# A change to a kernel

A Trainium2 kernel in raw Bass. Each change is traced through the code before it is run; then its result is given, and at the end why.

## The inputs

From the reference program:

~~~python
D_MODEL = 1024
BATCH = 1
SEQ = 128
DEPTH = 1
DEC_BATCH = 1
DEC_SEQ = 256
PAST_LEN = 128
GRID_W = 64
D_MIX = D_MODEL
D_RNN = D_MIX // 2
D_FOURIER = D_MIX - D_RNN
RNN_HEADS = 8
RNN_HEAD_DIM = D_RNN // RNN_HEADS
CONV_W = 4
CONV_LEFT = 2
RG_C = 8.0
FOURIER_GROUPS = 4
FOURIER_GROUP_DIM = D_FOURIER // FOURIER_GROUPS
D_IN = 2 * D_RNN + D_FOURIER
N_GROUPS = 4
EXPERTS_PER_GROUP = 4
N_EXPERTS = N_GROUPS * EXPERTS_PER_GROUP
TOP_K = 2
D_EXPERT = D_MODEL // 2
ALPHA = (2.0 * DEPTH) ** 0.25
BETA = (8.0 * DEPTH) ** -0.25
LN_EPS = 1e-5
N_MOD = 6
kernel_name = "hybrid_rglru_fnet_hmoe_flow_step"
~~~

The reference program's inputs, by name, type and shape:

~~~text
x_prompt: float32 [1, 128, 1024]
x_sample: float32 [1, 256, 1024]
state_rglru: float32 [1, 1, 2, 512]
c: float32 [1, 1024]
c_ctx: float32 [1024]
ln_in_g: float32 [1024]
ln_in_b: float32 [1024]
w_ada: float32 [1, 1024, 6144]
b_ada: float32 [1, 6144]
w_in: float32 [1, 1024, 1536]
conv_w: float32 [1, 4, 512]
conv_b: float32 [1, 512]
rg_wa: float32 [1, 2, 8, 64, 64]
rg_ba: float32 [1, 2, 512]
rg_wi: float32 [1, 2, 8, 64, 64]
rg_bi: float32 [1, 2, 512]
rg_lam: float32 [1, 2, 512]
fn_w: float32 [1, 4, 128, 128]
fn_b: float32 [1, 512]
w_out: float32 [1, 1024, 1024]
ln1_g: float32 [1, 1024]
ln1_b: float32 [1, 1024]
router_g_w: float32 [1, 1024, 4]
router_g_b: float32 [1, 4]
router_e_w: float32 [1, 1024, 16]
router_e_b: float32 [1, 16]
ex_w_gate: float32 [1, 16, 1024, 512]
ex_w_up: float32 [1, 16, 1024, 512]
ex_w_down: float32 [1, 16, 512, 1024]
ln2_g: float32 [1, 1024]
ln2_b: float32 [1, 1024]
~~~

## The kernel

This version passes the check below. Parts that the changes do not touch are left out, as marked.

~~~python
from contextlib import ExitStack
import numpy as np
import concourse.bass as bass
from concourse import mybir
F32 = mybir.dt.float32
F32R = mybir.dt.float32r
BF16 = mybir.dt.bfloat16
I32 = mybir.dt.int32
ALU = mybir.AluOpType
ACT = mybir.ActivationFunctionType
AX = mybir.AxisListType
P = 128
D = 1024
KD = D // P
SEQ = 128
LAT = 256
TOK = SEQ + LAT
NT = TOK // P
DR = D // 2
CR = DR // P
FG = 4
NE = 16
NG = 4
EPG = NE // NG
# ... lines 25 to 27 left out
ALPHA = 2.0 ** 0.25
LN_EPS = 1e-5
W = SEQ + 3 + LAT + 1
# ... lines 31 to 33 left out
XW = W + 3
UNIT = 4096
# ... lines 36 to 38 left out
HALF = P // 2
CAP = P
PASSES = TOK // CAP
NSLOT = 2 * TOK
HS = NSLOT // 2
XCOL = NSLOT + CAP
NU = 3 * NE
LAST = NE - 1
G2_AT = NE - 3
C_ID = 0
# ... lines 49 to 55 stand in the diff
F_CH, F_CTX, F_LAT = 0, 256, 384
F_TRI = F_LAT + 2 * LAT
NDFT = F_TRI + 2 * P
A_C, A_CTX, A_BADA, A_LNG, A_LNB, A_CW, A_CB, A_L1G, A_L1B, NA = 0, 8, 16, 64, 72, 80, 96, 100, 108, 116
B_BA, B_BI, B_LAM, B_ST, B_FB, NB = 0, 8, 16, 24, 32, 36
SH1, SC1, G1, SH2, SC2, G2 = range(6)
def constants():
    c = np.zeros((P, NCONST), np.float32)
    c[:, C_ID:C_ID + P] = np.eye(P)
    c[:, C_IOTA:C_IOTA + NSLOT] = np.arange(NSLOT)
    c[:, C_COD16:C_COD16 + NE] = NE - np.arange(NE)
    c[:, C_COD4:C_COD4 + NG] = NG - np.arange(NG)
    c[:, C_ROW] = np.arange(P) % HALF
    for pb in range(PASSES):
        c[:, C_ROW + 1 + pb] = np.arange(P) + pb * CAP
# ... lines 71 to 76 stand in the diff
    f = np.zeros((P, NDFT), np.float32)
    co, si = dft(P)
    f[:, 0:P], f[:, P:2 * P] = co, si
    f[:, F_TRI:F_TRI + P] = np.triu(np.ones((P, P)), 1)
# ... lines 81 to 90 left out
def build(nc, t):
    ctx = ExitStack()
    with ctx:
        def sem(name):
            return ctx.enter_context(nc.semaphore(name))
        def at(name, off, shape, dt=F32):
            return nc.alloc_sbuf_tensor_at(name, shape, dt, offset=off)
        base = (nc._sbuf_addr_for_side("left") + 31) // 32 * 32
        RB = UNIT * 4
        ring = [at(f"ring{s}", base + s * RB, [P, UNIT]) for s in range(RING)]
        o = base + RING * RB
        xn = at("xn", o, [P, NT, D])
        o += NT * D * 4
        place = [o]
        def keep(name, shape, dt=F32):
            n = int(np.prod(shape[1:])) * (2 if dt == BF16 else 4)
            n = (n + 31) // 32 * 32
            place[0] += n
            return at(name, place[0] - n, shape, dt)
        cst = keep("cst", [P, NCONST])
        tri_ones = keep("tri_ones", [P, 2, P], BF16)
        marks16 = keep("marks16", [P, NT, NE], BF16)
        before16 = keep("before16", [P, NT, NE], BF16)
        modT = keep("modT", [P, 6 * KD, 2])
        mrow = keep("mrow", [P, 512])
        cols = keep("cols", [P, NA + NB])
        cond = keep("cond", [P, KD, 2])
        cond32 = keep("cond32", [P, KD, 32])
        cmod = keep("cmod", [P, 2, KD, 2])
        bga = keep("bga", [P, 16])
        spl = keep("spl", [P, 6, 8])
        stat = keep("stat", [P, NT, 16])
        stin = keep("stin", [P, 16])
        small = keep("small", [P, 8])
        pw = keep("pw", [P, 2, NT])
        wk = keep("wk", [P, 2, NT])
        comb = keep("comb", [P, NT, NE])
        totoff = keep("totoff", [P, 2, NE])
# ... lines 129 to 135 stand in the diff
        rt = keep("rt", [P, 8, NT, NE])
        rs = keep("rs", [P, 12, NT])
        seltmp = at("seltmp", router0, [P, TOK])
        A0 = place[0]
        tts3 = at("tts3", A0 + 6144, [P, NT, D])
        tts = [tts3[:, i, :] for i in range(NT)]
        h2T = at("h2T", A0 + 18432, [P, KD, TOK])
# ... lines 143 to 149 stand in the diff
        Prow = at("Prow", A0 + 9216, [P, 2, TOK])
        selA = at("selA", A0 + 26624, [P, 2, HS])
        xTa = at("xTa", A0 + 12288, [P, KD // 2, XCOL])
        xTb = at("xTb", rows0, [P, KD // 2, XCOL])
        assert 12288 + KD // 2 * XCOL * 4 <= 26624 and KD // 2 * XCOL * 4 <= 16384
        xs = [at("xs0", A0 + 26624, [P, KD, CAP]), at("xs1", A0 + 30720, [P, KD, CAP])]
        sg = at("sg", A0 + 34816, [P, FE])
        hid = at("hid", A0 + 36864, [P, FE])
        hTs = at("hTs", A0 + 38912, [P, KF, CAP])
        selT = [at("selT0", A0 + 40960, [P, TOK], F32R), at("selT1", A0 + 70016, [P, TOK], F32R)]
        y12 = at("y12", A0 + 43008, [P, NT, D])
        yh = at("yh", A0, [P, D], F32R)
        yl = at("yl", A0 + 4096, [P, D], F32R)
        yh2 = at("yh2", A0 + 30720, [P, D], F32R)
        yl2 = at("yl2", A0 + 34816, [P, D], F32R)
        gsum = at("gsum", A0 + 26624, [P, D])
        ring.append(at("ring6", rows0 + 4 * D * 4, [P, UNIT]))
        g2r = at("g2r", rows0 + 4 * D * 4, [P, 2, D])
        ln2 = at("ln2", rows0 + 6 * D * 4, [P, 2, D])
# ... lines 169 to 176 stand in the diff
        dft = at("dft", o, [P, NDFT]); o += NDFT * 4
        maps = at("maps", o, [P, 2, FG * P]); o += 2 * FG * P * 4
        fnw = at("fnw", o, [P, FG, P]); o += FG * P * 4
        hfb = at("hfb", o, [P, 2, W]); o += 2 * W * 4
        nyq = at("nyq", o, [P, FG, HALF + P]); o += FG * (HALF + P) * 4
        assert o <= end
        rows = at("rows", rows0, [P, 8, D])
        o = A0
        gtmp = at("gtmp", o, [P, 3, 4, W])
        pos = at("pos", o, [P, 2, D])
        o += max(3 * 4 * W * 4, 2 * D * 4)
        xc = at("xc", o, [P, CR, W]); o += CR * W * 4
        xpad = at("xpad", o, [P, CR, XW + 1])
        fold = at("fold", o, [P, FG, TOK]); o += CR * (XW + 1) * 4
        lnin = at("lnin", o, [P, 2, D])
        wbd = at("wbd", o, [P, 16, P]); o += 16 * P * 4
        assert o <= B0, (o, B0)
        yfs = at("yfs", B0, [P, CR, TOK])
        assert CR * TOK * 4 <= 6272
        rowA = at("rowA", B0 + 2 * RB, [P, P])
        rowB = at("rowB", B0 + 2 * RB + P * 4, [P, P])
        PS = ctx.enter_context(nc.psum_tensor("PS", [P, 8, 512], F32))
        s = {n: sem(n) for n in (
            "const_in iota_in rowA_in rowB_in lnin_in wbd_in smallw_in ln1_in ln2_in rtr_in cols_ps "
            "cols_sb cond_done zeroed ln_xhat xT_ps xT_sb mrow_sb modT_ps mod_sb h_done win_ps win_sb "
            "conv_done gate_ps gate_act rec_v mult_done q_done ta_done sq_done scan_done gelu_t gelu_th "
# ... lines 203 to 209 stand in the diff
            "g2_ps g2_sb fin_done "
            "out_done var_done root_done").split()}
        pos_in = [sem(f"pos_in{i}") for i in range(NT - 1)]
        x_in = [sem(f"x_in{i}") for i in range(NT)]
# ... lines 214 to 235 left out
        GATE_AFTER = {4: 0, 5: 2, 9: 4, 10: 6}
        ADA = [(SH1, 0), (SC1, 0), (SH1, 1), (SC1, 1), (G1, 0), (G1, 1), (SH2, 0), (SH2, 1), (SC2, 0), (SC2, 1),
               (G2, 0), (G2, 1)]
# ... lines 239 to 245 stand in the diff
            t["ex_w_down"][0].rearrange("e (k p) n -> p e k n", p=P),
        ]
        ring_base = [sum(1 for u in range(NP1) if (u + 1) % RING == k) if k < RING else 0 for k in range(SLOTS)]
        def unit(e, j):
            if j < 2:
                return j if e == 0 else 3 * e - 1 + j
            return min(3 * e + 4, NU - 1)
        order = sorted((unit(e, j), e, j) for e in range(NE) for j in range(3))
# ... lines 254 to 257 left out
        def used(eng, v):
            need(eng, "unit_used", v + 1)
        def tokens_of(eng, e):
            return eng.value_load(cnt[0:1, 1 + e:2 + e], min_val=0, max_val=TOK)
        def fork(eng, n, few, many):
            with eng.If(n > HALF):
                many()
            with eng.Else():
                few()
        def most_of(eng):
            return eng.value_load(cnt[0:1, 0:1], min_val=0, max_val=TOK)
        def overflow(eng, most, body):
            with eng.If(most > CAP):
                with eng.Fori(1, PASSES) as pb:
                    with eng.If(most > pb * CAP):
                        with eng.Fori(0, NE) as e:
                            body(pb * NE + e - NE, pb, e)
# ... lines 275 to 283 left out
        def _(sp):
            for i in range(NT):
                tokens = t["x_prompt"][0] if i == 0 else t["x_sample"][0, (i - 1) * P:i * P]
                sp.dma_start(xn[:, i, :], tokens).then_inc(x_in[i], 16)
                if i > 0:
                    sp.dma_start(pos[:, i - 1, :], t["pos"][(i - 1) * P:i * P]).then_inc(pos_in[i - 1], 16)
            for u, (src, c0) in enumerate(p1_units):
                if u >= RING:
                    sp.wait_ge(s["p1_used"], used_before.get(u, u + 1 - RING))
# ... lines 293 to 301 left out
                if u == 12:
                    sp.dma_start(cst[:, C_IOTA:], t["const"][:, C_IOTA:]).then_inc(s["iota_in"], 16)
            for v, e, j in order:
                if v < RING:
                    sp.wait_ge(s["p1_used"], NP1 + 1 - RING + v)
                elif v < SLOTS:
                    sp.wait_ge(s["x1_done"], NT)
# ... lines 309 to 316 left out
            def again(k, pb, e):
                sp.wait_ge(s["ov_acc"], k * NT + 1)
                for j in range(3):
                    sp.dma_start(unit3(ring[j], D if j == 2 else 512),
                                 experts[j][:, bass.ds(e, 1)].rearrange("p a k n -> p (a k) n")).then_inc(s["ov_in"], 16)
            overflow(sp, most, again)
            for i in range(NT):
                sp.wait_ge(s["fin_done"], i + 1)
                dst = t["y_prompt"][0] if i == 0 else t["y_sample"][0, (i - 1) * P:i * P]
                sp.dma_start(dst, y12[:, i, :]).then_inc(s["out_done"], 16)
            sp.wait_ge(s["out_done"], 16 * NT)
        @block.scalar
        def _(act):
            n_step = [0]
            def root(n):
                i = n % NT
                act.wait_ge(s["var_done"], n + 1)
                act.activation(stat[:, i, 13:14], stat[:, i, 13:14], ACT.Sqrt).then_inc(s["root_done"], 1)
            def link(ins):
                n_step[0] += 1
                ins.then_inc(s["act_step"], 1)
                act.wait_ge(s["act_step"], n_step[0])
            act.dma_start(rowA[0:NA, :], t["colsA"]).then_inc(s["rowA_in"], 16)
            act.dma_start(cst[:, 0:C_IOTA], t["const"][:, 0:C_IOTA]).then_inc(s["const_in"], 16)
# ... lines 341 to 348 left out
            def ada_rows(n):
                act.wait_ge(s["p1_used"], ADA_COUNT[n])
                need(act, "modT_ps", n)
                act.copy(mrow[:, :], PS[:, ABANK[n], :]).then_inc(s["mrow_sb"], 1)
            def x_cols(i):
                if i == 0:
                    act.wait_ge(s["zeroed"], 3)
                for hf in range(2):
                    act.wait_ge(s["xT_ps"], 2 * i + hf + 1)
                    act.copy(hT[:, 4 * hf:4 * hf + 4, TC[i]:TC[i] + P],
# ... lines 359 to 368 left out
            def gate(it):
# ... lines 370 to 379 left out
                link(act.activation(tr, PS[:, 4, 0:W], ACT.Tanh, bias=bga[:, 4 * d + c:4 * d + c + 1], scale=0.5))
                act.activation(q_, PS[:, 5, 0:W], ACT.Tanh, bias=bga[:, 8 + 4 * d + c:9 + 4 * d + c], scale=0.5)\
# ... lines 382 to 390 left out
            for w in range(12):
                if w in GATE_WITHIN:
                    gate(GATE_WITHIN[w])
                if w % 4 == 3:
                    act.wait_ge(s["p1_used"], 5 + w // 4)
# ... lines 396 to 398 left out
                src = PS[:, w % 4, 0:W]
                if w < 4:
                    act.copy(xpad[:, c, 2:2 + W], src).then_inc(s["win_sb"], 1)
                elif w < 8:
                    act.copy(xf[:, c, :], src).then_inc(s["win_sb"], 1)
                else:
                    act.copy(gr[:, c, :], src).then_inc(s["win_sb"], 1)
# ... lines 406 to 409 left out
                if w == 8:
                    act.wait_ge(s["maps_ps"], 1)
                    act.copy(maps[:, :, :], PS[:, 6:8, :]).then_inc(s["maps_sb"], 1)
            def z_copy(g):
# ... lines 414 to 416 left out
                act.copy(Z[:, g % 2, :], PS[:, 6 + g % 2, 0:TOK]).then_inc(s["z_sb"], 1)
# ... lines 418 to 423 left out
            act.copy(tri_ones[:, :, :], dft[:, F_TRI:].rearrange("p (a n) -> p a n", n=P)).then_inc(s["tri_done"], 1)
            ada_rows(4)
            act.wait_ge(s["gelu_t"], CR)
# ... lines 427 to 429 left out
            act.wait_ge(s["yr_done"], CR)
            for r in range(6):
                act.wait_ge(s["row_ps"], r + 1)
                act.copy(rows[:, r, :], PS[:, 6:8, :].rearrange("p a n -> p (a n)")).then_inc(s["row_sb"], 1)
                if r == 1:
                    root(NT)
                if r == 0:
                    for k, n in enumerate(("ln1_g", "ln1_b")):
                        act.dma_start(rows[:, 6 + k, :], t[n].partition_broadcast(P)).then_inc(s["ln1_in"], 16)
            def h2_copies(i):
                act.wait_ge(s["h2T_ps"], i + 1)
                act.copy(h2T[:, :, i * P:(i + 1) * P], PS[:, 2 * i:2 * i + 2, :].rearrange("p a (k n) -> p (a k) n", n=P))\
                    .then_inc(s["h2T_sb"], 1)
            def h2_high(i):
                act.wait_ge(s["h2_done"], i + 1)
# ... lines 445 to 463 stand in the diff
                dst = (xTa if k < KD // 2 else xTb)[:, k % (KD // 2), h * HS:(h + 1) * HS]
                act.copy(dst, PS[:, 4 + n % 4, 0:HS]).then_inc(s["disp_sb"], 1)
            act.wait_ge(s["route_done"], 1)
            for n in range(KD):
                if n == 0:
                    act.wait_ge(s["h2lo"], NT)
                    act.wait_ge(s["lg_ps"], 1)
                x_out(n)
# ... lines 472 to 496 stand in the diff
                fork(act, counts[e],
                     lambda: act.activation(sg[:, 0:FE // 2], PS[:, 0, 0:FE // 2], ACT.Tanh, scale=0.5)
                     .then_inc(s["sg_done"], 1),
                     lambda: act.activation(sg[:, :], PS[:, 0, :], ACT.Tanh, scale=0.5).then_inc(s["sg_done"], 1))
            def hid_out(e):
                act.wait_ge(s["ht_ps"], e + 1)
                if e:
                    used(act, unit(e - 1, 2))
                fork(act, counts[e],
                     lambda: act.copy(hTs[:, 0:2, :], PS[:, 2, 0:2 * P].rearrange("p (c n) -> p c n", n=P))
                     .then_inc(s["hts_done"], 1),
                     lambda: act.copy(hTs[:, :, :], PS[:, 2, :].rearrange("p (c n) -> p c n", n=P))
                     .then_inc(s["hts_done"], 1))
            def y_out(e):
                used(act, unit(e, 2))
                if e < LAST:
                    need(act, "c_ps", NT * e)
                need(act, "yl_done", e)
                if e == 0:
                    act.wait_ge(s["disp_sb"], 2 * KD)
                dst = y_parts(e)[0]
# ... lines 518 to 524 stand in the diff
                if n == 0:
                    used(act, unit(NE - 2, 0))
                act.wait_ge(s["g2_ps"], n + 1)
                act.copy(g2r[:, n // 2, (n % 2) * 512:(n % 2 + 1) * 512], PS[:, 7, :]).then_inc(s["g2_sb"], 1)
            for e in range(NE):
                if e + 1 < NE:
# ... lines 531 to 536 left out
                if e + 2 < NE:
                    x_in(e + 2)
# ... lines 539 to 544 left out
            def again(k, pb, e):
                off = act.value_load(cnt[0:1, bass.ds(pb * NE + e + 1 + NE, 1)], min_val=0, max_val=NSLOT)
                act.wait_ge(s["ov_acc"], k * NT + 1)
                act.copy(xs[0][:, 0:KD // 2, :], xTa[:, :, bass.ds(off, CAP)])
                act.copy(xs[0][:, KD // 2:, :], xTb[:, :, bass.ds(off, CAP)]).then_inc(s["ov_xs"], 1)
# ... lines 550 to 552 left out
                act.copy(hTs[:, :, :], PS[:, 2, :].rearrange("p (c n) -> p c n", n=P)).then_inc(s["ov_hts"], 1)
                act.wait_ge(s["ov_y"], k + 1)
                act.copy(yh[:, :], PS[:, 3:5, :].rearrange("p a n -> p (a n)")).then_inc(s["ov_yh"], 1)
# ... lines 556 to 559 left out
        def _(dve):
# ... lines 561 to 565 left out
            def link(ins):
                step(ins)
                dve.wait_ge(s["dve_step"], n_step[0])
            def norm_var(x, st):
                step(dve.bn_stats(st[:, 0:6], x[:, 0:512]))
                link(dve.bn_stats(st[:, 6:12], x[:, 512:1024]))
                link(dve.bn_aggr(st[:, 12:14], st[:, 0:12].rearrange("p (a b) -> p a b", b=6)))
                dve.tensor_scalar(st[:, 13:14], st[:, 13:14], LN_EPS, None, ALU.add).then_inc(s["var_done"], 1)
# ... lines 574 to 577 left out
            def norm_stats(x, st):
                norm_var(x, st)
# ... lines 580 to 591 left out
            for i in range(NT):
                dve.wait_ge(x_in[i], 16)
                if i > 0:
                    dve.wait_ge(pos_in[i - 1], 16)
                    link(dve.tensor_tensor(xn[:, i, :], xn[:, i, :], pos[:, i - 1, :], ALU.add))
                norm_stats(xn[:, i, :], stat[:, i, :])
                dve.tensor_scalar(xn[:, i, :], xn[:, i, :], stat[:, i, 12:13], stat[:, i, 13:14],
# ... lines 599 to 615 left out
            def mod_out(n):
                c0 = ADA[n][0] * KD + 4 * ADA[n][1]
                dve.wait_ge(s["modT_ps"], next(g for g in ADA_GROUPS if g > n))
                dve.tensor_tensor(modT[:, c0:c0 + 4, :], PS[:, 7, 2 * c0:2 * c0 + 8].rearrange("p (n s) -> p n s", s=2),
                                  cols[:, A_BADA + c0:A_BADA + c0 + 4].unsqueeze(2).broadcast_to([P, 4, 2]),
                                  ALU.add).then_inc(s["mod_sb"], 1)
            def modulate(hf):
                mod_out(2 * hf)
                mod_out(2 * hf + 1)
                dve.wait_ge(s["mod_sb"], 2 * hf + 2)
# ... lines 626 to 644 left out
            for c in range(CR):
                dve.wait_ge(s["win_sb"], c + 1)
                for k in range(4):
# ... lines 648 to 654 left out
                    else:
                        dve.scalar_tensor_tensor(out=xc[:, c, :], in0=xpad[:, c, k:k + W], scalar=cw,
                                                 in1=xc[:, c, :], op0=ALU.mult, op1=ALU.add).then_inc(s["conv_done"], 1)
            def folds():
                dve.wait_ge(s["win_sb"], 8)
                dve.wait_ge(s["conv_done"], CR)
                dve.wait_ge(s["zeroed"], 4)
                for n, (c0, m) in enumerate(SEG):
# ... lines 663 to 667 left out
                    step(dve.tensor_copy(nyq[:, :, n * HALF:n * HALF + 1], xf[:, :, c0 + h:c0 + h + 1]))
# ... lines 669 to 677 left out
            def fourier_out(g):
                dve.wait_ge(s["f_ps"], g + 1)
                dve.tensor_scalar(yfs[:, g, :], PS[:, g, 0:TOK], cols[:, NA + B_FB + g:NA + B_FB + g + 1], None,
# ... lines 681 to 720 left out
            dve.wait_ge(s["p1_used"], 7)
            dve.wait_ge(s["gelu_th"], 1)
            for c in range(CR):
# ... lines 724 to 730 left out
                if c == 1:
                    mod_out(4)
                    mod_out(5)
            for n in range(6, 10):
                mod_out(n)
            dve.wait_ge(s["mod_sb"], 10)
# ... lines 737 to 745 left out
            for i in range(NT):
                link(dve.tensor_tensor(xn[:, i, :], xn[:, i, :], lnin[:, 0, :], ALU.mult))
                step(dve.tensor_tensor(xn[:, i, :], xn[:, i, :], lnin[:, 1, :], ALU.add))
            dve.wait_ge(s["row_sb"], 2)
            dve.wait_ge(s["dve_step"], n_step[0])
            def low_part(i):
                dve.wait_ge(s["h2hi"], i + 1)
# ... lines 753 to 767 stand in the diff
                step(dve.scalar_tensor_tensor(out=m, in0=x, scalar=stat[:, i, 12:13], in1=rows[:, 2 + q, :],
                                              op0=ALU.subtract, op1=ALU.mult))
                norm_root(stat[:, i, :])
                dve.scalar_tensor_tensor(out=m, in0=m, scalar=stat[:, i, 13:14], in1=rows[:, 4 + q, :],
                                         op0=ALU.mult, op1=ALU.add).then_inc(s["h2_done"], 1)
                dve.tensor_scalar(x, x, stat[:, i, 12:13], stat[:, i, 13:14], ALU.subtract, ALU.mult)\
                    .then_inc(s["x1n"], 1)
            low_part(0)
            low_part(1)
            dve.wait_ge(s["lg_ps"], 1)
            dve.wait_ge(s["rtr_in"], 64)
            link(dve.tensor_tensor(lg[:, :, :], PS[:, 0, 0:NT * 20].rearrange("p (i n) -> p i n", n=20),
                                   rb[:, :].unsqueeze(1).broadcast_to([P, NT, 20]), ALU.add))
            gl, el = lg[:, :, 0:NG], lg[:, :, NG:]
            def wide(v, n):
                return v.unsqueeze(2).broadcast_to([P, NT, n])
            def first_max(x, n, code, oh, mx, tmp):
                link(dve.tensor_reduce(mx, x, AX.X, ALU.max))
                link(dve.tensor_tensor(tmp, x, wide(mx, n), ALU.is_equal))
                cd = cst[:, code:code + n].unsqueeze(1).broadcast_to([P, NT, n])
# ... lines 788 to 792 left out
            og, oh1, oh2, asg = rt[:, 0, :, 0:NG], rt[:, 1], rt[:, 2], marks16[:, :, :]
            first_max(gl, NG, C_COD4, og, rs[:, 0, :], rt[:, 4, :, 0:NG])
            link(dve.tensor_tensor(rt[:, 5, :, 0:NG], gl, wide(rs[:, 0, :], NG), ALU.subtract))
            marks = og.unsqueeze(3).broadcast_to([P, NT, NG, EPG])
# ... lines 797 to 801 left out
            first_max(rt[:, 7], NE, C_COD16, oh1, rs[:, 1, :], rt[:, 4])
            link(dve.scalar_tensor_tensor(out=rt[:, 7], in0=oh1, scalar=-2e30, in1=rt[:, 7], op0=ALU.mult, op1=ALU.add))
            first_max(rt[:, 7], NE, C_COD16, oh2, rs[:, 2, :], rt[:, 4])
# ... lines 805 to 807 left out
            link(dve.tensor_tensor_scan(rt[:, 3].rearrange("p i e -> p (i e)"), cst[:, C_SEG:C_SEG + NT * NE],
# ... lines 809 to 812 left out
            place_ps = PS[:, 1, 0:NT * NE].rearrange("p (i e) -> p i e", e=NE)
            step(dve.tensor_tensor(rt[:, 3], place_ps, oh1, ALU.mult))
            step(dve.tensor_tensor(rt[:, 4], place_ps, oh2, ALU.mult))
            step(dve.tensor_copy(totoff[:, :, :], PS[:, 1, NT * NE:(NT + 2) * NE].rearrange("p (a e) -> p a e", e=NE)))
            dve.wait_ge(s["dve_step"], n_step[0] - 1)
            step(dve.tensor_reduce(pw[:, 0, :], rt[:, 3], AX.X, ALU.add))
# ... lines 819 to 826 stand in the diff
                dve.tensor_scalar(selA[:, m % 2, :], cst[:, C_IOTA + h * HS:C_IOTA + (h + 1) * HS], pw[:, 0, i:i + 1],
                                  None, ALU.is_equal).then_inc(s["selA_done"], 1)
            def pick2(m):
                h, i = m // NT, m % NT
                dve.wait_ge(s["selA_done"], m + 1)
# ... lines 832 to 834 left out
                dve.scalar_tensor_tensor(out=sel[:, i, h * HS:(h + 1) * HS], in0=cst[:, C_IOTA + h * HS:C_IOTA + (h + 1) * HS],
                                         scalar=pw[:, 1, i:i + 1], in1=selA[:, m % 2, :], op0=ALU.is_equal, op1=ALU.add)\
                    .then_inc(s["sel_done"], 1)
            dve.wait_ge(s["iota_in"], 16)
            pick(0)
# ... lines 840 to 845 stand in the diff
            step(dve.tensor_copy(cnt[:, 0:1], small[:, 0:1]))
            step(dve.tensor_copy(cnt[:, 1:1 + NE], tot))
            for pb in range(PASSES):
                step(dve.tensor_scalar(cnt[:, 1 + NE + pb * NE:1 + NE + (pb + 1) * NE], off, float(pb * CAP),
                                       float(NSLOT), ALU.add, ALU.min))
            dve.wait_ge(s["dve_step"], n_step[0])
            dve.nop().then_inc(s["route_done"], 1)
            for q in range(1 + PASSES):
                row = cst[:, C_ROW + q:C_ROW + q + 1]
                link(dve.tensor_scalar(io[:, q, :], off, row, 1.0, ALU.add, ALU.add))
                link(dve.scalar_tensor_tensor(out=io[:, q, :], in0=tot, scalar=row, in1=io[:, q, :], op0=ALU.is_gt,
                                              op1=ALU.mult))
                dve.tensor_scalar(io[:, q, :], io[:, q, :], -1.0, None, ALU.add).then_inc(s["io_done"], 1)
            dve.wait_ge(s["pos_pool"], 2)
            link(dve.tensor_reduce(rs[:, 6, :], rt[:, 6, :, 0:NG], AX.X, ALU.add))
# ... lines 861 to 864 left out
            step(dve.tensor_tensor(rt[:, 3], oh1, wide(wk[:, 0, :], NE), ALU.mult))
            link(dve.tensor_tensor(rt[:, 4], oh2, wide(wk[:, 1, :], NE), ALU.mult))
            dve.tensor_tensor(comb[:, :, :], rt[:, 3], rt[:, 4], ALU.add).then_inc(s["comb_done"], 1)
            counts = {}
            def silu(e):
                counts[e] = tokens_of(dve, e)
                dve.wait_ge(s["sg_done"], e + 1)
                fork(dve, counts[e],
# ... lines 873 to 877 left out
            def hidden(e):
                used(dve, unit(e, 1))
                dve.wait_ge(s["silu_done"], e + 1)
                need(dve, "ht_ps", e)
                fork(dve, counts[e],
# ... lines 883 to 887 left out
            def choose(e):
                if e == 0:
                    dve.wait_ge(s["io_done"], 1 + PASSES)
                    dve.wait_ge(s["prow_sb"], 1)
                    dve.wait_ge(s["comb_done"], 1)
                    dve.wait_ge(s["disp_sb"], 2 * KD)
# ... lines 894 to 901 left out
                fork(dve, counts[e], lambda: rows_of(0), lambda: rows_of(1))
            def y_low(e):
                dve.wait_ge(s["yh_done"], e + 1)
                high, low = y_parts(e)
                fork(dve, counts[e],
# ... lines 907 to 920 left out
            def settle(i):
# ... lines 922 to 926 left out
                step(dve.scalar_tensor_tensor(out=m, in0=xn[:, i, :], scalar=ALPHA, in1=m, op0=ALU.mult, op1=ALU.add))
# ... lines 928 to 963 left out
            def again(k, pb, e):
# ... lines 965 to 971 left out
                row = io[:, bass.ds(pb + 1, 1), bass.ds(e, 1)].rearrange("p a b -> p (a b)")
# ... lines 973 to 979 left out
                for i in range(NT):
                    dve.wait_ge(s["ov_c"], k * NT + i + 1)
                    dve.wait_ge(s["ov_acc"], k * NT + i + 1)
                    dve.scalar_tensor_tensor(out=gsum[:, :], in0=PS[:, 5:7, :].rearrange("p a n -> p (a n)"),
                                             scalar=comb[:, i, bass.ds(e, 1)], in1=g2r[:, 1 if i else 0, :],
# ... lines 985 to 988 left out
            def spread(i):
                st, m = stat[:, i, :], y12[:, i, :]
# ... lines 991 to 997 left out
            norm_var(y12[:, 0, :], stat[:, 0, :])
            norm_var(y12[:, 1, :], stat[:, 1, :])
            spread(0)
            norm_var(y12[:, 2, :], stat[:, 2, :])
# ... lines 1002 to 1004 left out
        def _(pool):
            n_step = [0]
            def link(ins):
                n_step[0] += 1
                ins.then_inc(s["pool_step"], 1)
                pool.wait_ge(s["pool_step"], n_step[0])
# ... lines 1011 to 1013 left out
            pool.memset(xpad[:, :, 2 + W:XW], 0.0)
            pool.memset(hT[:, :, SEQ:SEQ + 3], 0.0)
            pool.memset(hT[:, :, W - 1:W], 0.0).then_inc(s["zeroed"], 1)
# ... lines 1017 to 1019 left out
                g = gtmp[:, 1, it % 4]
                link(pool.tensor_scalar(g, g, 1.0, None, ALU.add))
                pool.tensor_tensor(g, g, xc[:, it // 2, :], ALU.mult).then_inc(s["q_done"], 1)
# ... lines 1023 to 1037 stand in the diff
            pool.wait_ge(s["lg_ps"], 1)
# ... lines 1039 to 1044 stand in the diff
            pe.wait_ge(s["const_in"], 16)
            pe.wait_ge(s["rowA_in"], 16)
            pe.transpose(PS[:, 0, 0:NA], rowA[0:NA, :], cst[0:NA, C_ID:C_ID + NA])
            pe.wait_ge(s["rowB_in"], 16)
            pe.transpose(PS[:, 0, NA:NA + NB], rowB[0:NB, :], cst[0:NB, C_ID:C_ID + NB]).then_inc(s["cols_ps"], 1)
            def ada_sums(n, u):
# ... lines 1051 to 1058 left out
                for k in range(KD):
                    j = k % 4
                    mm = pe.matmul(PS[32 * j:32 * j + 32, ABANK[n], :], cond32[:, k, :], w[:, k, :],
                                   start=(k < 4), stop=(k >= 4))
                mm.then_inc(s["p1_used"], 1)
            def ada_cols(n):
                c0 = ADA[n][0] * KD + 4 * ADA[n][1]
                if n in ADA_GROUPS:
                    pe.wait_ge(s["mod_sb"], n)
                pe.wait_ge(s["mrow_sb"], n + 1)
                for q in range(4):
                    mm = pe.matmul(PS[:, 7, 2 * (c0 + q):2 * (c0 + q) + 2], mrow[:, q * P:(q + 1) * P],
                                   cst[:, C_SUM:C_SUM + 2], start=True, stop=True)
                mm.then_inc(s["modT_ps"], 1)
            pe.wait_ge(s["cond_done"], 6)
            def x_cols(i):
# ... lines 1075 to 1077 left out
                for k in range(KD):
                    mm = pe.transpose(PS[:, 2 * i + k // 4, (k % 4) * P:(k % 4 + 1) * P], xn[:, i, k * P:(k + 1) * P], ident)
# ... lines 1080 to 1088 left out
            def gate(it):
# ... lines 1090 to 1096 left out
                for gi in range(2):
                    mm = pe.matmul(PS[:, 4 + gi, 0:W], wbd[:, 8 * gi + 4 * d + c, :], xc[:, c, :],
                                   start=True, stop=True)
                mm.then_inc(s["gate_ps"], 1)
            def project(w, ks):
# ... lines 1102 to 1109 left out
                for k in ks:
                    if w == 0:
                        pe.wait_ge(s["h_done"], k + 1)
                    mm = pe.matmul(PS[:, w % 4, 0:W], wt[:, k, (w % 4) * P:(w % 4 + 1) * P], hT[:, k, :],
# ... lines 1114 to 1116 left out
                if ks[-1] == KD - 1:
                    mm.then_inc(s["p1_used" if w % 4 == 3 else "win_ps"], 1)
            def chan_maps():
                pe.wait_ge(s["smallw_in"], 32)
                pe.wait_ge(s["mod_sb"], 4)
# ... lines 1122 to 1126 left out
            def chan_dft(g):
# ... lines 1128 to 1134 left out
                pe.matmul(PS[0:HALF, b, 0:P], fold[:, g, 0:HALF], co, start=True, stop=True)
                pe.matmul(PS[HALF:P, b, 0:P], fold[:, g, HALF:P], si, start=True, stop=False)
                pe.matmul(PS[HALF:P, b, 0:P], nyq[:, g, 0:HALF], co, start=False, stop=True)
                pe.matmul(PS[:, b, P:2 * P], fold[:, g, P:2 * P], co, start=True, stop=True)
                pe.matmul(PS[:, b, 2 * P:3 * P], fold[:, g, 2 * P:3 * P], si, start=True, stop=False)
                pe.matmul(PS[:, b, 2 * P:3 * P], nyq[:, g, HALF:], co, start=False, stop=True).then_inc(s["z_ps"], 1)
            def pos_dft(g):
# ... lines 1142 to 1144 left out
                for m in range(2):
                    mm = pe.matmul(PS[:, g, SEQ:TOK], z[:, (1 + m) * P:(2 + m) * P],
# ... lines 1147 to 1176 left out
            def row(r, j, q):
                if r > 0:
                    pe.wait_ge(s["row_sb"], r)
                else:
                    pe.wait_ge(s["mod_sb"], 10)
# ... lines 1182 to 1190 left out
            for i in range(NT):
                for h in range(2):
                    if i == 0:
                        p1_loaded(pe, 13 + h)
                    for n, c in enumerate((4, 5, 6, 7, 0, 1, 2, 3)):
                        x = mixT[:, c, i * P:(i + 1) * P] if c < CR else yfs[:, c - CR, i * P:(i + 1) * P]
                        if h == 0 and i == 0 and c < CR:
# ... lines 1198 to 1200 left out
                        if n == KD - 1 and i == NT - 1:
                            mm.then_inc(s["p1_used"], 1)
# ... lines 1203 to 1205 left out
                            row(n_row, *row_order[n_row])
                            n_row += 1
            def h2_cols(i):
                pe.wait_ge(s["h2_done"], i + 1)
# ... lines 1210 to 1228 stand in the diff
            ada_sums(10, 15)
            ada_sums(11, 16)
            ada_cols(10)
            pe.wait_ge(s["tri_done"], 1)
            pe.wait_ge(s["assign_done"], 2)
            for i in range(NT + 2):
                for j in range(min(i, NT - 1) + 1):
                    mm = pe.matmul(PS[:, 1, NE * i:NE * (i + 1)], tri_ones[:, 0 if j == i else 1, :],
                                   (before16 if i == NT + 1 else marks16)[:, j, :],
                                   start=(j == 0), stop=(i >= NT and j == NT - 1))
                if i < NT:
                    for j in range(NT):
                        mm = pe.matmul(PS[:, 1, NE * i:NE * (i + 1)], tri_ones[:, 1, :], before16[:, j, :],
# ... lines 1242 to 1244 left out
            def dispatch(n):
                h, k = n // KD, n % KD
                if n >= 4:
                    pe.wait_ge(s["disp_sb"], n - 3)
                for i in range(NT):
                    if k == 0:
                        pe.wait_ge(s["sel_done"], h * NT + i + 1)
                    for part in (h2H, h2L):
                        mm = pe.matmul(PS[:, 4 + n % 4, 0:HS], part[:, i, k * P:(k + 1) * P],
                                       sel[:, i, h * HS:(h + 1) * HS], start=(i == 0 and part is h2H),
                                       stop=(i == NT - 1 and part is h2L))
# ... lines 1256 to 1263 stand in the diff
            for q in range(2):
                for i in range(NT):
                    mm = pe.matmul(PS[:, 2 + q, i * P:(i + 1) * P], pw[:, q, i:i + 1].broadcast_to([P, P]), ident,
                                   start=True, stop=True)
            mm.then_inc(s["prow_ps"], 1)
            for n in range(KD, 2 * KD):
                dispatch(n)
            counts = {}
            def project_in(e, j):
                v = unit(e, j)
                if j == 0:
                    counts[e] = tokens_of(pe, e)
                    need(pe, "silu_done", e)
                    pe.wait_ge(s["xs_ready"], e + 1)
# ... lines 1278 to 1280 left out
                w, x = weights(v), xs[e % 2]
                def few():
                    for k in range(KD):
                        for h in range(2):
                            mm = pe.matmul(PS[HALF * h:HALF * (h + 1), j, 0:FE // 2], x[:, k, 0:HALF],
                                           w[:, k, h * (FE // 2):(h + 1) * (FE // 2)], start=(k == 0), stop=(k == KD - 1))
                    mm.then_inc(s["unit_used"], 1)
                def many():
                    for k in range(KD):
                        mm = pe.matmul(PS[:, j, :], x[:, k, :], w[:, k, :], start=(k == 0), stop=(k == KD - 1))
                    mm.then_inc(s["unit_used"], 1)
                fork(pe, counts[e], few, many)
            def turn(e):
                pe.wait_ge(s["hid_done"], e + 1)
                need(pe, "hts_done", e)
                if e == 0:
                    pe.wait_ge(s["prow_sb"], 1)
# ... lines 1298 to 1301 left out
                fork(pe, counts[e], lambda: tiles(2), lambda: tiles(4))
            def project_out(e):
                v = unit(e, 2)
# ... lines 1305 to 1309 left out
                def few():
                    for f in range(KF):
                        x = hTs[:, f % 2, HALF * (f // 2):HALF * (f // 2 + 1)]
                        for h in range(2):
                            mm = pe.matmul(PS[HALF * h:HALF * (h + 1), 3, :], x, w[:, f, h * 512:(h + 1) * 512],
                                           start=(f == 0), stop=(f == KF - 1))
                    mm.then_inc(s["unit_used"], 1)
                def many():
                    for f in range(KF):
                        for h in range(2):
                            mm = pe.matmul(PS[:, 3 + h, :], hTs[:, f, :], w[:, f, h * 512:(h + 1) * 512],
                                           start=(f == 0), stop=(f == KF - 1))
                    mm.then_inc(s["unit_used"], 1)
                fork(pe, counts[e], few, many)
            def combine(e, i):
# ... lines 1325 to 1330 left out
                elif e == LAST - 1:
                    if i == 0:
                        pe.wait_ge(s["hid_done"], NE)
# ... lines 1334 to 1340 left out
                def few():
                    for q, part in enumerate(parts):
                        for h in range(2):
                            mm = pe.matmul(PS[:, b + h, :], m[HALF * h:HALF * (h + 1), i * P:(i + 1) * P],
                                           part[HALF * h:HALF * (h + 1), 0:512], start=(q == 0), stop=(q == 1))
                    mm.then_inc(s["c_ps"], 1)
                def many():
                    for q, part in enumerate(parts):
                        for h in range(2):
                            mm = pe.matmul(PS[:, b + h, :], m[:, i * P:(i + 1) * P], part[:, h * 512:(h + 1) * 512],
                                           start=(q == 0), stop=(q == 1))
                    mm.then_inc(s["c_ps"], 1)
                fork(pe, counts[e], few, many)
# ... lines 1354 to 1445 left out
~~~

## The check

Each version is built for the chip and then run in the instruction-level simulator with its race detector on. The run must end, and the outputs must be finite and agree with the reference within bounds. A version can fail by a data race, a semaphore race, a deadlock, NaN or inf, wrong values, a read of memory that it has not written, or a refusal by the build. The simulator fills memory that was never written with NaN and refuses most reads of bytes that still belong to an earlier tile.

## Change 1, to the kernel above

~~~diff
--- before.py
+++ after.py
@@ -49,7 +49,8 @@
 C_COD16 = 128
 C_COD4 = C_COD16 + 16
 C_SUM = C_COD4 + 4
-C_ROW = C_SUM + 2
+C_LG = C_SUM + 2
+C_ROW = C_LG + NG + NE
 C_SEG = C_ROW + 4
 C_IOTA = C_SEG + 3 * NE
 NCONST = C_IOTA + NSLOT
@@ -71,6 +72,8 @@
     c[:, C_SEG:C_SEG + 3 * NE] = (np.arange(3 * NE) % NE != 0)
     for q in range(2):
         c[q::32, C_SUM + q] = 1
+    for q in range(NG + NE):
+        c[q::32, C_LG + q] = 1
     def dft(n):
         a = 2 * np.pi * (np.outer(np.arange(n), np.arange(n)) % n) / n
         return np.cos(a) / np.sqrt(n), np.sin(a) / np.sqrt(n)
@@ -129,7 +132,7 @@
         io = keep("io", [P, 1 + PASSES, NE])
         cnt = keep("cnt", [P, 1 + NE + PASSES * NE], I32)
         strow = keep("strow", [P, P])
-        wr = keep("wr", [P, KD, NG + NE])
+        wr = keep("wr", [P, KD, 32])
         rb = keep("rb", [P, NG + NE])
         lg = keep("lg", [P, NT, NG + NE])
         router0 = place[0]
@@ -143,7 +146,7 @@
         h2H = at("h2H", A0 + 30720, [P, NT, D], F32R)
         h2L = at("h2L", A0 + 43008, [P, NT, D], F32R)
         B0 = A0 + 39296
-        rows0 = A0 + 55680
+        rows0 = A0 + 55296
         end = rows0 + 8 * D * 4
         assert end <= base + nc.sbuf_bytes_remaining
         sel = at("sel", A0, [P, NT, NSLOT], F32R)
@@ -169,8 +172,9 @@
         hT = at("hT", B0, [P, KD, W])
         mixT = at("mixT", B0 + 6272, [P, CR, TOK])
         rtmp = at("rtmp", B0 + KD * W * 4, [P, 2, W])
-        assert KD * W * 4 + 2 * W * 4 <= RB and 6272 + CR * TOK * 4 <= KD * W * 4 and B0 + RB == rows0
-        o = B0 + RB
+        assert KD * W * 4 + 2 * W * 4 <= RB and 6272 + CR * TOK * 4 <= KD * W * 4
+        assert B0 + KD * W * 4 + 2 * W * 4 <= rows0
+        o = rows0
         gr = at("gr", o, [P, CR, W]); o += CR * W * 4
         xf = at("xf", o, [P, FG, W]); o += FG * W * 4
         Z = at("Z", o, [P, 2, TOK]); o += 2 * TOK * 4
@@ -203,7 +207,7 @@
             "gelu_done yr_done maps_ps maps_sb fold_done z_ps z_sb f_ps yf_sb row_ps row_sb mix_ps x1n "
             "x1_done h2_done mod2_done h2hi h2lo h2T_ps h2T_sb lg_ps assign_done rank_ps route_done "
             "pos_pool p1_used state_done st_ps st_row st_out tri_done dve_step act_step pool_step "
-            "pw_done selA_done sel_done prow_ps prow_sb disp_ps disp_sb tail0 io_done comb_done "
+            "pw_done selA_done sel_done prow_ps prow_sb disp_ps disp_sb tail0 lgp_ps lgp_sb wr_zero io_done comb_done "
             "unit_used xs_ready sg_done silu_done hid_done ht_ps hts_done yh_done yl_done selA2 selT_done "
             "c_ps acc_done main_done ov_in ov_xs ov_g ov_u ov_sg ov_silu ov_hid ov_ht ov_hts ov_y ov_yh "
             "ov_yl ov_selA ov_sel ov_c ov_part ov_acc "
@@ -239,7 +243,7 @@
         ADA_GROUPS = [2, 4, 6, 10, 12]
         ADA_UNIT = [0, 1, 3, 4, 7, 8, 9, 10, 11, 12, 15, 16]
         ADA_COUNT = [1, 2, 3, 4, 8, 9, 10, 11, 12, 13, 16, 17]
-        ABANK = [6, 6, 4, 6] + [5, 4] * 3 + [6, 6]
+        ABANK = [6, 6, 4, 6] + [5, 4] * 3 + [3, 3]
         experts = [
             t["ex_w_gate"][0].rearrange("e (k p) n -> p e k n", p=P),
             t["ex_w_up"][0].rearrange("e (k p) n -> p e k n", p=P),
@@ -445,19 +449,47 @@
                 if i == 0:
                     act.wait_ge(s["p1_used"], 15)
                 act.copy(h2H[:, i, :], tts[i]).then_inc(s["h2hi"], 1)
+            def logit_copies(i):
+                act.wait_ge(s["lgp_ps"], i + 1)
+                act.copy(mrow[:, i * P:(i + 1) * P], PS[:, 6 + i % 2, i * P:(i + 1) * P]).then_inc(s["lgp_sb"], 1)
             root(NT + 1)
             h2_copies(0)
             h2_copies(1)
+            act.wait_ge(s["modT_ps"], 10)
+            logit_copies(0)
+            logit_copies(1)
             root(NT + 2)
             h2_high(0)
             h2_high(1)
             h2_copies(2)
+            logit_copies(2)
+            act.wait_ge(s["lg_ps"], 1)
             ada_rows(10)
             h2_high(2)
             ada_rows(11)
             act.wait_ge(s["assign_done"], 1)
             act.activation(rt[:, 6, :, 0:NG], rt[:, 5, :, 0:NG], ACT.Exp).then_inc(s["pos_pool"], 1)
             act.activation(rs[:, 5, :], rs[:, 4, :], ACT.Exp).then_inc(s["pos_pool"], 1)
+            counts = {}
+            def x_in(e):
+                n = counts[e] = tokens_of(act, e)
+                off = act.value_load(cnt[0:1, 1 + NE + e:2 + NE + e], min_val=0, max_val=NSLOT)
+                dst = xs[e % 2]
+                if e == 0:
+                    act.wait_ge(s["disp_sb"], KD)
+                    act.wait_ge(s["sel_done"], 2 * NT)
+                    act.wait_ge(s["tail0"], 1)
+                if e == 1:
+                    act.wait_ge(s["disp_sb"], 2 * KD)
+                if e >= 2:
+                    used(act, unit(e - 2, 1))
+                def few():
+                    act.copy(dst[:, 0:KD // 2, 0:HALF], xTa[:, :, bass.ds(off, HALF)])
+                    act.copy(dst[:, KD // 2:, 0:HALF], xTb[:, :, bass.ds(off, HALF)]).then_inc(s["xs_ready"], 1)
+                def many():
+                    act.copy(dst[:, 0:KD // 2, :], xTa[:, :, bass.ds(off, CAP)])
+                    act.copy(dst[:, KD // 2:, :], xTb[:, :, bass.ds(off, CAP)]).then_inc(s["xs_ready"], 1)
+                fork(act, n, few, many)
             def x_out(n):
                 h, k = n // KD, n % KD
                 act.wait_ge(s["disp_ps"], n + 1)
@@ -472,25 +504,9 @@
             act.wait_ge(s["prow_ps"], 1)
             act.copy(Prow[:, :, :], PS[:, 2:4, 0:TOK]).then_inc(s["prow_sb"], 1)
             for n in range(KD, 2 * KD):
+                if n == KD + 1:
+                    x_in(0)
                 x_out(n)
-            counts = {}
-            def x_in(e):
-                n = counts[e] = tokens_of(act, e)
-                off = act.value_load(cnt[0:1, 1 + NE + e:2 + NE + e], min_val=0, max_val=NSLOT)
-                dst = xs[e % 2]
-                if e == 0:
-                    act.wait_ge(s["disp_sb"], 2 * KD)
-                    act.wait_ge(s["sel_done"], 2 * NT)
-                    act.wait_ge(s["tail0"], 1)
-                if e >= 2:
-                    used(act, unit(e - 2, 1))
-                def few():
-                    act.copy(dst[:, 0:KD // 2, 0:HALF], xTa[:, :, bass.ds(off, HALF)])
-                    act.copy(dst[:, KD // 2:, 0:HALF], xTb[:, :, bass.ds(off, HALF)]).then_inc(s["xs_ready"], 1)
-                def many():
-                    act.copy(dst[:, 0:KD // 2, :], xTa[:, :, bass.ds(off, CAP)])
-                    act.copy(dst[:, KD // 2:, :], xTb[:, :, bass.ds(off, CAP)]).then_inc(s["xs_ready"], 1)
-                fork(act, n, few, many)
             def gate_tanh(e):
                 used(act, unit(e, 0))
                 need(act, "hid_done", e)
@@ -518,7 +534,6 @@
                 fork(act, counts[e],
                      lambda: act.copy(dst[:, 0:512], PS[:, 3, :]).then_inc(s["yh_done"], 1),
                      lambda: act.copy(dst[:, :], PS[:, 3:5, :].rearrange("p a n -> p (a n)")).then_inc(s["yh_done"], 1))
-            x_in(0)
             x_in(1)
             gate_tanh(0)
             def g2_copy(n):
@@ -753,15 +768,24 @@
                 dve.wait_ge(s["h2_done"], i + 1)
                 dve.tensor_tensor(h2L[:, i, :], tts[i], h2H[:, i, :].bitcast(F32), ALU.subtract).then_inc(s["h2lo"], 1)
             for i in range(NT):
+                x, m = xn[:, i, :], tts[i]
+                mixed = PS[:, 2 * i:2 * i + 2, :].rearrange("p a n -> p (a n)")
                 if i < NT - 1:
                     dve.wait_ge(s["mix_ps"], i + 1)
+                    link(dve.tensor_tensor(m, mixed, rows[:, 1 if i else 0, :], ALU.mult))
+                    link(dve.scalar_tensor_tensor(out=x, in0=x, scalar=ALPHA, in1=m, op0=ALU.mult, op1=ALU.add))
+                    norm_var(x, stat[:, i, :])
                 else:
-                    dve.wait_ge(s["p1_used"], 15)
-                x, m = xn[:, i, :], tts[i]
-                link(dve.tensor_tensor(m, PS[:, 2 * i:2 * i + 2, :].rearrange("p a n -> p (a n)"),
-                                       rows[:, 1 if i else 0, :], ALU.mult))
-                link(dve.scalar_tensor_tensor(out=x, in0=x, scalar=ALPHA, in1=m, op0=ALU.mult, op1=ALU.add))
-                norm_var(x, stat[:, i, :])
+                    for h in range(2):
+                        to = slice(512 * h, 512 * (h + 1))
+                        dve.wait_ge(s["p1_used"], 14 + h)
+                        link(dve.tensor_tensor(m[:, to], mixed[:, to], rows[:, 1, to], ALU.mult))
+                        link(dve.scalar_tensor_tensor(out=x[:, to], in0=x[:, to], scalar=ALPHA, in1=m[:, to],
+                                                      op0=ALU.mult, op1=ALU.add))
+                        link(dve.bn_stats(stat[:, i, 6 * h:6 * h + 6], x[:, to]))
+                    link(dve.bn_aggr(stat[:, i, 12:14], stat[:, i, 0:12].rearrange("p (a b) -> p a b", b=6)))
+                    dve.tensor_scalar(stat[:, i, 13:14], stat[:, i, 13:14], LN_EPS, None, ALU.add)\
+                        .then_inc(s["var_done"], 1)
                 q = 1 if i else 0
                 if i == 0:
                     dve.wait_ge(s["row_sb"], 6)
@@ -819,8 +843,6 @@
             step(dve.tensor_reduce(pw[:, 1, :], rt[:, 4], AX.X, ALU.add))
             dve.wait_ge(s["dve_step"], n_step[0])
             dve.nop().then_inc(s["pw_done"], 1)
-            for n in range(10, 12):
-                mod_out(n)
             def pick(m):
                 h, i = m // NT, m % NT
                 need(dve, "sel_done", m - 1)
@@ -840,6 +862,9 @@
             for m in range(1, 2 * NT):
                 pick(m)
                 pick2(m - 1)
+                if m == NT:
+                    for n in range(10, 12):
+                        mod_out(n)
             pick2(2 * NT - 1)
             tot, off = totoff[:, 0, :], totoff[:, 1, :]
             link(dve.tensor_reduce(small[:, 0:1], tot, AX.X, ALU.max))
@@ -1023,15 +1048,11 @@
             pool.wait_ge(s["conv_done"], CR)
             for it in range(8):
                 q_item(it)
+            pool.memset(wr[:, :, NG + NE:], 0.0).then_inc(s["wr_zero"], 1)
             pool.dma_start(wr[:, :, 0:NG], t["router_g_w"][0].rearrange("(k p) n -> p k n", p=P)).then_inc(s["rtr_in"], 16)
-            pool.dma_start(wr[:, :, NG:], t["router_e_w"][0].rearrange("(k p) n -> p k n", p=P)).then_inc(s["rtr_in"], 16)
+            pool.dma_start(wr[:, :, NG:NG + NE], t["router_e_w"][0].rearrange("(k p) n -> p k n", p=P)).then_inc(s["rtr_in"], 16)
             pool.dma_start(rb[:, 0:NG], t["router_g_b"].partition_broadcast(P)).then_inc(s["rtr_in"], 16)
             pool.dma_start(rb[:, NG:], t["router_e_b"].partition_broadcast(P)).then_inc(s["rtr_in"], 16)
-            pool.wait_ge(s["ln1_in"], 32)
-            for i in range(NT):
-                pool.wait_ge(s["x1n"], i + 1)
-                link(pool.tensor_tensor(xn[:, i, :], xn[:, i, :], rows[:, 6, :], ALU.mult))
-                pool.tensor_tensor(xn[:, i, :], xn[:, i, :], rows[:, 7, :], ALU.add).then_inc(s["x1_done"], 1)
             pool.wait_ge(s["st_row"], 1)
             pool.dma_start(t["new_state"], strow[0:2 * CR, :]).then_inc(s["st_out"], 16)
             pool.wait_ge(s["st_out"], 16)
@@ -1039,6 +1060,12 @@
             pool.wait_ge(s["h2lo"], NT)
             pool.memset(xTa[:, :, NSLOT:], 0.0)
             pool.memset(xTb[:, :, NSLOT:], 0.0).then_inc(s["tail0"], 1)
+            pool.wait_ge(s["sel_done"], 2 * NT)
+            pool.wait_ge(s["ln1_in"], 32)
+            for i in range(NT):
+                pool.wait_ge(s["x1n"], i + 1)
+                link(pool.tensor_tensor(xn[:, i, :], xn[:, i, :], rows[:, 6, :], ALU.mult))
+                pool.tensor_tensor(xn[:, i, :], xn[:, i, :], rows[:, 7, :], ALU.add).then_inc(s["x1_done"], 1)
         @block.tensor
         def _(pe):
             ident = cst[:, C_ID:C_ID + P]
@@ -1210,19 +1237,28 @@
                 for k in range(KD):
                     mm = pe.transpose(PS[:, 2 * i + k // 4, (k % 4) * P:(k % 4 + 1) * P], tts[i][:, k * P:(k + 1) * P], ident)
                 mm.then_inc(s["h2T_ps"], 1)
-            def logits(i):
+            def logit_parts(i):
                 pe.wait_ge(s["h2T_sb"], i + 1)
                 for k in range(KD):
-                    mm = pe.matmul(PS[:, 0, 20 * i:20 * i + 20], h2T[:, k, i * P:(i + 1) * P], wr[:, k, :],
-                                   start=(k == 0), stop=(k == KD - 1))
-                return mm
+                    j = k % 4
+                    mm = pe.matmul(PS[32 * j:32 * j + 32, 6 + i % 2, i * P:(i + 1) * P], wr[:, k, :], h2T[:, k, i * P:(i + 1) * P],
+                                   start=(k < 4), stop=(k >= 4))
+                mm.then_inc(s["lgp_ps"], 1)
+            def logits(i):
+                pe.wait_ge(s["lgp_sb"], i + 1)
+                return pe.matmul(PS[:, 0, 20 * i:20 * i + 20], mrow[:, i * P:(i + 1) * P], cst[:, C_LG:C_LG + 20],
+                                 start=True, stop=True)
             pe.wait_ge(s["row_sb"], 6)
             h2_cols(0)
             h2_cols(1)
             pe.wait_ge(s["rtr_in"], 64)
+            pe.wait_ge(s["wr_zero"], 1)
+            logit_parts(0)
+            logit_parts(1)
             logits(0)
             logits(1)
             h2_cols(2)
+            logit_parts(2)
             logits(2).then_inc(s["lg_ps"], 1)
             pe.wait_ge(s["state_done"], 8)
             pe.transpose(PS[0:8, 2, 128:256], stin[:, 0:8], ident).then_inc(s["st_ps"], 1)
@@ -1256,8 +1292,9 @@
                 mm.then_inc(s["disp_ps"], 1)
             pe.wait_ge(s["h2hi"], NT)
             pe.wait_ge(s["h2lo"], NT)
-            pe.wait_ge(s["mod_sb"], 12)
             for n in range(KD):
+                if n == 3:
+                    pe.wait_ge(s["mod_sb"], 12)
                 dispatch(n)
             pe.wait_ge(s["pw_done"], 1)
             pe.wait_ge(s["st_row"], 1)
~~~

### Trace

1. The hunks in order.
   - Constants: a 20-column `C_LG` is inserted, shifting `C_ROW`, `C_SEG` and `C_IOTA`. `c[q::32, C_LG + q] = 1`.
   - `wr` grows from 20 to 32 columns. `rows0` falls from A0+55680 to A0+55296, and `gr` onward starts at `rows0`.
   - Semaphores `lgp_ps`, `lgp_sb`, `wr_zero` are added. `ABANK[10:12]` goes from bank 6 to bank 3.
   - ACT: `logit_copies` goes into `mrow`, with waits on `modT_ps` 10 and `lg_ps`. `x_in(0)` moves to n = KD+1.
   - DVE: the mix of tile 2 is split into halves. `mod_out(10..11)` moves into the pick loop.
   - Pool: `wr` memset is added; the x1 loop moves after `tail0` and `sel_done`.
   - PE: `logit_parts` use banks 6/7, `logits` sum through `C_LG`, and the `mod_sb` 12 wait moves to n == 3.

2. Does the space still fit?
   - NCONST was 970 (3880 B, padded 3904) and is 990 (3960 B, padded 3968). `wr` goes 640 to 1024 B. That is +448, and `rows0` gives back 384, so `end` moves by +64.
   - With RING = 6 (the extra buffer is `ring6`): ring 98304, `xn` 12288, A0 part 55296+32768 = 88064, sum 198656.
   - The keeps: `cst` 3968, `tri_ones` 512, two bf16 marks 192, `modT` 384, `mrow` 2048, `cols` 608, `cond` 64, `cond32` 1024, `cmod` 128, `bga` 64, `spl` 192, `stat` 192, `stin` 64, `small` 32, `pw`/`wk` 64, `comb` 192, `totoff` 128, `io` 256, `cnt` 288, `strow` 512, `wr` 1024, `rb` 96, `lg` 256, `rt` 1536, `rs` 160. These make 13984.
   - The total is 212640 plus `base`. The Trainium skill's SBUF page gives about 208 KiB usable, 212992 B, leaving 352 B. It fits if the unprinted `base` is small.

3. Does the lower `rows0` make overlaps?
   - `h2L` and `y12` end at 43008+12288 = 55296, exactly `rows0`. `rtmp` ends at 39296+12416+3104 = 54816.
   - `xTb` ends at 55296+14336 = 69632, before `selT1` at 70016..71552, which ends before `ring6` at 71680.
   - `rowA`/`rowB`, at `rows0`+16768..17792, stay inside `dft` (15488..20096), as they did at 16384. The `dft` load is in left-out lines. `nyq` ends at 32416, below 32768.

4. Do the new logits compute the same sums?
   - k = 0..7 lands in quadrant j = k%4 with `start=(k < 4)`, so each quadrant gets two products. Output is 32 partitions × 128 columns.
   - `C_LG` column q has ones on partitions q, 32+q, 64+q, 96+q, so `mrow.T @ C_LG` gives [tokens, 20].
   - Columns 20..31 of `wr` are zeroed by Pool before `wr_zero`, awaited by PE. The DMAs fill 0:4 and 4:20, disjoint bytes. Nothing unwritten is read, and `C_LG` lies in the first `const` DMA.

5. Can banks 6/7 or `mrow` collide?
   - Tile 0 uses bank 6, tile 1 bank 7, tile 2 bank 6 again. `logits(0)` waits `lgp_sb` 1 before `logit_parts(2)`, so ACT's read of bank 6 is over.
   - Before them, `row_sb` 6 ends ACT's row reads of 6:8. DVE's `mod_out(6..9)` on bank 7 comes before `h2_done`, which `h2_cols` awaits.
   - ACT waits `modT_ps` 10 before writing `mrow`, so `ada_cols(9)` has read it, and `lg_ps` before `ada_rows(10)`, so `logits` has. The three slices are columns 0..383, disjoint.
   - `ada_cols(10)` writes bank 7 after `lgp_sb` 3. No two parties meet.

6. Bank 3 for `ada_sums(10)` and `(11)`: `h2_cols(1)` used banks 2,3 and `h2T_sb` 2 was awaited in `logit_parts(1)`. The state transpose is in bank 2. Both entries shared one bank before as well, so the reuse between 10 and 11 is the left-out lines' business, unchanged by the number. `Prow` writes bank 3 later than `ada_cols(11)`, which waits `mrow_sb` 12.

7. Does the moved `mod_out` deadlock with PE?
   - `dispatch(0)` needs `sel_done` 1..3; `pick2(0..2)` are issued by m = 3, before `mod_out`. So `dispatch(0..2)` on banks 4,5,6 run.
   - `mod_out(10)` waits `modT_ps` 12, from `ada_cols(11)`. It must precede dispatch, since the old order demanded `mod_sb` 12 there.
   - `dispatch(3)` is bank 7, which DVE reads, and it waits `mod_sb` 12. Bank 6 for n = 2 was last read by `logit_copies(2)`, before `lg_ps`.

8. Can ACT block the tile-2 chain? ACT holds `root(NT+2)` behind `logit_copies(1)`, which needs `h2_done` 2, `rtr_in` and `wr_zero`. `h2_done` 2 needs only `root(NT+1)`, issued earlier. Then `logit_copies(2)` needs `h2_done` 3, after `root(NT+2)`. No cycle.

9. Split mix of tile 2: `p1_used` is raised on the last tile of each h, so 14 after h = 0 and 15 after h = 1, in PE order. DVE reads bank 4 while PE fills bank 5, different banks. Each `bn_stats` is linked before `bn_aggr`, and `var_done` is raised once, so the root count holds.

10. Is the early `x_in(0)` safe?
   - It reads `xTa`/`xTb` columns `off`..`off`+127 with `off` the exclusive prefix of expert 0, that is 0. `disp_sb` KD = 8 means columns 0..383 of all eight k are written.
   - `xs[0]` is 26624..30720, over `selA` (ended by `sel_done` 6) and `h2T`, but not over `h2H` at 30720, which dispatch still reads. `xs[1]` does cover `h2H`, and `x_in(1)` waits `disp_sb` 16.
   - `tail0` depends on `st_row`, `st_out`, `h2lo`; PE required `st_row` before `prow_ps` anyway. `counts` is read after `route_done`.

11. Late x1 on Pool:
   - `rows[6:8]` sit at `rows0`+24576, under `ring6`; SP loads `ring6` only after `x1_done` NT. Units v < 6 come before in the order, and `sel_done` 6 needs none of v ≥ 6, so no cycle.
   - `xn` is next read in `settle`. Any expert past the first slots uses a unit loaded after `x1_done`, so a chain orders it.
   - The tail memset, now without `x1n` waits, lands on `rows` 0..3 and `tts` only after `h2lo` 3, when DVE is done with both.

12. Forecast: no fault certain on any schedule was found. The riskiest access is `x_in(0)` into `xs[0]`, closed by `act.wait_ge(s["sel_done"], 2 * NT)` and `act.wait_ge(s["disp_sb"], KD)`. The remaining doubt is the 352 B of space and the left-out waits. A pass is expected.

Verdict before the run: it passes the check (chance of passing: 82 in 100).

### Result

The version passed the check. It also gave the right result on a Trainium2 chip.

## Why change 1 passed

A near version failed with a data race:

~~~text
PsumBankConflict: PSUM bank conflict (core 0): PE WRITE(PS) and the earlier Activation READ(PS) both use PSUM bank 6, partitions 0-31, and nothing orders them: the earlier instruction is Activation instruction #102 and engine PE is only synchronized with Activation instructions through #101.
Prior Instruction I-538 : ACT TensorCopy wait:S[lgp_ps]>=1 out=[dt.float32@mrow_61_set:[[512, 128], [1, 128]]] in=[dt.float32@PS_set+3072:[[4096, 128], [1, 128]]]  update:S[lgp_sb]++1
[cut]
~~~

From that version to this one:

~~~diff
--- before.py
+++ after.py
@@ -452,5 +452,5 @@
             def logit_copies(i):
                 act.wait_ge(s["lgp_ps"], i + 1)
-                act.copy(mrow[:, i * P:(i + 1) * P], PS[:, 6, i * P:(i + 1) * P]).then_inc(s["lgp_sb"], 1)
+                act.copy(mrow[:, i * P:(i + 1) * P], PS[:, 6 + i % 2, i * P:(i + 1) * P]).then_inc(s["lgp_sb"], 1)
             root(NT + 1)
             h2_copies(0)
@@ -1242,5 +1242,5 @@
                 for k in range(KD):
                     j = k % 4
-                    mm = pe.matmul(PS[32 * j:32 * j + 32, 6, i * P:(i + 1) * P], wr[:, k, :], h2T[:, k, i * P:(i + 1) * P],
+                    mm = pe.matmul(PS[32 * j:32 * j + 32, 6 + i % 2, i * P:(i + 1) * P], wr[:, k, :], h2T[:, k, i * P:(i + 1) * P],
                                    start=(k < 4), stop=(k >= 4))
                 mm.then_inc(s["lgp_ps"], 1)
~~~

The weak point is the PSUM bank of the per-tile logit sums. PE issues `logit_parts(0)` and `logit_parts(1)` back to back. The only wait between them is `pe.wait_ge(s["h2T_sb"], i + 1)`, and ACT's `logit_copies(0)` comes after both `h2_copies`, so that wait cannot cover the copy. `lgp_sb` is first awaited in `logits(0)`, after both writes.

The near version put every tile in bank 6. Its message names ACT #102, the copy that waits on `lgp_ps` >= 1, against a PE write to bank 6, partitions 0-31, with PE synchronized only through #101. The PE instruction has no printed id; it is likely the first matmul of `logit_parts(1)`. The two tiles use different columns, which does not help: by the Trainium skill's PSUM page, two engines may not access one bank and 32-partition quadrant together, whatever the address.

`6 + i % 2` in both lines sends tile 1 to bank 7. Tile 2 returns to bank 6, but `logits(0)` and `logits(1)` have by then waited for `lgp_sb` 1 and 2, so ACT's read is over. Bank 7 is next written by `ada_cols(10)`, after `logits(2)` waits for `lgp_sb` 3.

The passing version also ran correctly on a chip. The near version on a chip: not run.

The trace in hindsight. The forecast was right. Step 5 decided it: it gives the two banks and the `lgp_sb` wait before tile 2. Step 12 instead called `x_in(0)` the riskiest access.

Step 8, "needs only `root(NT+1)`", is false: `h2_done` 2 also needs `row_sb` 6, `mix_ps` 2 and `root(NT)`.

Step 11, "lands on `rows` 0..3 and `tts`", is false: of the four `xTa` tails, at A0+15360, 18944, 22528 and 26112, three fall in `h2T` (18432 to 30720). Pool's `pool.wait_ge(s["lg_ps"], 1)` covers those.

Step 6, "`Prow` writes bank 3", names the wrong party: ACT's copy into `Prow` reads banks 2 and 3, and PE's matmuls of `pw` before `prow_ps` write them.

Steps 6, 9 and 11 rest partly on left-out lines: `ada_sums`, `ada_cols(11)`, the mix matmul's bank, `settle`. The passing run settles the doubt about the space at the build, and the doubt about those waits in the simulator.

To carry over. When per-tile results pass from PE to ACT through PSUM and PE issues the next tile before waiting for the copy, check that consecutive tiles use different banks or different 32-partition quadrants, and that a wait that covers the copy comes before a bank and quadrant is reused; disjoint columns of one bank and quadrant do not suffice.
